# A change to a kernel

A Trainium2 kernel in Tile for eight cores. Each change is traced through the code before it is run; then its result is given, and at the end why.

## The inputs

From the reference program:

~~~python
D_MODEL = 1024
BATCH = 1
SEQ = 512
DEPTH = 2
GRID_W = 64
CTX_LEN = 256
N_MIXERS = 2
N_SSD_LAYERS = (DEPTH + 1) // 2
N_POOL_LAYERS = DEPTH // 2
EPS = 1e-6
SSD_D_INNER = 2 * D_MODEL
SSD_HEAD_DIM = 64
SSD_HEADS = SSD_D_INNER // SSD_HEAD_DIM
SSD_GROUPS = 8
SSD_HPG = SSD_HEADS // SSD_GROUPS
SSD_STATE = 128
SSD_CONV = 5
SSD_CHUNK = 128
SSD_BC_DIM = SSD_GROUPS * SSD_STATE
SSD_CONV_DIM = SSD_D_INNER + 2 * SSD_BC_DIM
SSD_IN_DIM = SSD_D_INNER + SSD_CONV_DIM + 2 * SSD_HEADS
POOL_WINDOWS = (2, 4, 8, 16)
POOL_GROUPS = len(POOL_WINDOWS)
POOL_GROUP_DIM = D_MODEL // POOL_GROUPS
PEER_HEADS = 8
PEER_NKEYS = 128
PEER_EXPERTS = PEER_NKEYS * PEER_NKEYS
PEER_DKEY = 256
PEER_HALF = PEER_DKEY // 2
PEER_TOPK = 16
PEER_BLOCK = 128
kernel_name = 'hybrid_ssd_pool_peer_dit'
~~~

The reference program's inputs, by name, type and shape, before any split over the cores:

~~~text
x: bfloat16 [1, 512, 1024]
c: bfloat16 [1, 1024]
ctx: bfloat16 [1, 256, 1024]
c_ctx: bfloat16 [1024]
mod_w: bfloat16 [2, 1024, 6144]
mod_b: bfloat16 [2, 6144]
norm_w: bfloat16 [2, 2, 1024]
ssd_in_w: bfloat16 [1, 1024, 6208]
ssd_conv_w: bfloat16 [1, 5, 4096]
ssd_conv_b: bfloat16 [1, 4096]
ssd_dt_bias: bfloat16 [1, 2, 32]
ssd_a_log: bfloat16 [1, 2, 32]
ssd_d: bfloat16 [1, 32]
ssd_norm_w: bfloat16 [1, 2048]
ssd_out_w: bfloat16 [1, 2048, 1024]
pool_w: bfloat16 [1, 4, 256, 256]
pool_scale: bfloat16 [1, 1024]
peer_q_w: bfloat16 [2, 1024, 2048]
peer_keys: bfloat16 [2, 8, 2, 128, 128]
peer_u: bfloat16 [2, 16384, 1024]
peer_v: bfloat16 [2, 16384, 1024]
final_norm_w: bfloat16 [1024]
~~~

## The kernel

This version passes the check below. Parts that the changes do not touch are left out, as marked.

~~~python
import numpy as np
import ml_dtypes
import concourse.bass as bass
from concourse import mybir
from contextlib import ExitStack
BF = mybir.dt.bfloat16
F32 = mybir.dt.float32
U32 = mybir.dt.uint32
I32 = mybir.dt.int32
AF = mybir.ActivationFunctionType
OP = mybir.AluOpType
AX = mybir.AxisListType
RG = [list(range(8))]
EPS = 1e-6
ds = bass.ds
NPB = ml_dtypes.bfloat16
RECTS = ((0, 1, 16), (1, 2, 8), (2, 4, 5), (4, 8, 3), (8, 16, 1))
NC = 54
def input_shard_spec():
    a = ("core_a", "core_b", "hbm")
    return {
        "peer_u": (None, a, None),
# ... lines 23 to 33 left out
def _consts():
# ... lines 35 to 47 left out
    iot = np.tile(np.repeat(127.0 - np.arange(128, dtype=np.float32), 16)[None], (128, 1))
    rank = np.tile(np.repeat(15.0 - np.arange(16, dtype=np.float32), 16)[None], (128, 1))
# ... lines 50 to 55 left out
    ci = np.tile(np.array(codes, np.int32)[None], (128, 1))
    pt = np.zeros((8, 64, 4, 8, 64), np.float32)
    for g, k in enumerate((2, 4, 8, 16)):
        lo = k // 2
        hi = k - 1 - lo
        def win(n):
            m = np.zeros((n, n), np.float32)
            for t in range(n):
                a, b = max(t - lo, 0), min(t + hi + 1, n)
                m[t, a:b] = 1.0 / (b - a)
            return m
        rw, cw = win(8), win(64)
# ... lines 68 to 70 left out
    io = np.concatenate([iot, rank], 1)
    sd = np.stack([ident[:, (r % 2) * 64:(r % 2) * 64 + 64] for r in range(8)])
    return sd.astype(NPB), cb.astype(NPB), cb2.astype(NPB), io.astype(NPB), cf, ci, pt.reshape(8, 64, 2048).astype(NPB)
def _body(tc, ins, outs, dbg=None):
    nc = tc.nc
    V, S, G, T, SY = nc.vector, nc.scalar, nc.gpsimd, nc.tensor, nc.sync
    if dbg is None:
        def _nodbg(*a):
            pass
        dbg = _nodbg
    pid = nc.partition_id()
    sd_np, cb_np, cb2_np, io_np, cf_np, ci_np, pt_np = _consts()
    sd_d = nc.inline_tensor(sd_np, name="k_sd")
    cb_d = nc.inline_tensor(cb_np, name="k_cb")
    cb2_d = nc.inline_tensor(cb2_np, name="k_cb2")
    io_d = nc.inline_tensor(io_np, name="k_io")
    cf_d = nc.inline_tensor(cf_np, name="k_cf")
    ci_d = nc.inline_tensor(ci_np, name="k_ci")
# ... lines 89 to 93 left out
    with cp as cpool, wp as wpool, pp as psum:
        def mm_ps(shape=(128, 512), dt=F32, tag="mm", bufs=4):
            return psum.tile(list(shape), dt, name=tag, tag=tag, bufs=bufs)
        def tp_ps(shape, dt=BF):
            return psum.tile(list(shape), dt, name="tp", tag="tp", bufs=2)
        def sm_ps(shape, dt=F32):
            return psum.tile(list(shape), dt, name="sm", tag="sm", bufs=2)
        cb = cpool.tile([128, 256], BF, name="cb")
        identb = cb[:, 0:128]
        onesb = cb[:, 128:256]
        io = cpool.tile([128, 2304], BF, name="io")
        iot = io[:, 0:2048].rearrange("p (n t) -> p n t", t=16)
        rank = io[:, 2048:2304].rearrange("p (a k) -> p a k", k=16)
        ci = cpool.tile([128, 128 + NC], I32, name="ci")
        vc = cpool.tile([128, 44], F32, name="vc")
        vc2 = cpool.tile([128, 42], F32, name="vc2")
        selid = cpool.tile([128, 64], BF, name="selid")
        epst = cpool.tile([128, 2], F32, name="epst")
        V.memset(epst[:], EPS)
        mall0 = cpool.tile([128, 8, 12], F32, name="mall0")
        mall1 = cpool.tile([128, 8, 6], F32, name="mall1")
        xT = cpool.tile([128, 8, 64], F32, name="xT")
        def nw(l, n):
            return vc[:, (l * 2 + n) * 8:(l * 2 + n) * 8 + 8]
        m0v = mall0[:].rearrange("p r (f v) -> p (r f) v", v=2)
        m1v = mall1[:].rearrange("p r f -> p (r f)")
        def mcol(l, c):
            return m0v[:, c * 8:c * 8 + 8, 0] if l == 0 else m1v[:, c * 8:c * 8 + 8]
        def rsqrt(pool, ap, scale, shape, tg):
            m_ = pool.tile(shape, F32, name="rq_m" + tg)
            S.activation(m_[:], ap, AF.Sqrt, bias=epst[0:shape[0], 0:1], scale=scale)
            V.reciprocal(out=m_[:], in_=m_[:])
            return m_
        def warm_sqrt(ap):
            S.activation(epst[0:1, 1:2], ap, AF.Sqrt, bias=epst[0:1, 0:1], scale=0.0)
        UT = wpool.tile([128, 8, 2048], BF, name="UT")
        QW = wpool.tile([128, 2, 8, 256], BF, name="QW")
        KT = wpool.tile([128, 4, 128], BF, name="KT")
        NU = 12
        W = {}
        nosync = mybir.DependencyInfo(mybir.DependencyClass.NoSync, mybir.DependencyReason.DATA)
        def load_v(l, gate):
            VW = W["pool"].tile([128, 16, 1024], BF, name="VW", tag="VW")
            W["V"] = VW
            vv = ins["peer_v"][l].rearrange("(e p) d -> p e d", p=128)
            V.tensor_copy(VW[0:1, :, 0:1].rearrange("p (a b) c -> p a (b c)", b=2)[:, :, 0:1], gate.unsqueeze(1).to_broadcast([1, 8, 1]))
            for j in range(8):
                SY.dma_start(out=VW[:, j * 2:(j + 1) * 2, :], in_=vv[:, j * 2:(j + 1) * 2, :])
        def un_tile(gate=None):
            un = wpool.tile([128, 1024], BF, name="un", bufs=NU)
            if gate is not None:
                V.tensor_copy(un[0:1, 0:1], gate)
            return un
        def load_qk(gate):
            kn = un_tile(gate)
            SY.dma_start(out=kn[:, 0:512].rearrange("p (a c) -> p a c", a=4), in_=ins["peer_keys"].rearrange("l h k n c -> n (l h k) c"))
            kp = tp_ps([128, 4, 128])
            for i in range(4):
                T.transpose(kp[:, i, :], kn[:, i * 128:(i + 1) * 128], identb)
            S.copy(KT[:], kp[:])
            V.tensor_copy(selid[0:1, 0:1], gate)
            SY.dma_start(out=selid[:], in_=sd_d[ds(pid, 1), :, :].rearrange("o p t -> (o p) t"))
            qv = ins["peer_q_w"].rearrange("l (k p) n -> l p k n", p=128)
            for l in range(2):
                V.tensor_copy(QW[0:1, l, 0, 0:1], gate)
                SY.dma_start(out=QW[:, l], in_=qv[l])
        def load_u(l, es, gate=None, after=None):
            uv = ins["peer_u"][l].rearrange("(e p) d -> p e d", p=128)
            for e in es:
                un = un_tile(gate)
                SY.dma_start(out=un[:], in_=uv[:, e, :])
                up = tp_ps([128, 8, 128])
                for k in range(8):
                    t_ = T.transpose(up[:, k, :], un[:, k * 128:(k + 1) * 128], identb)
                    if k == 0 and after is not None:
                        tc.add_manual_dep(t_.ins, after.ins.name, nosync, reason="fills the gaps of the critical path")
                if e % 2 == 0:
                    S.copy(UT[:, :, e * 128:(e + 1) * 128], up[:])
                else:
                    V.tensor_copy(UT[:, :, e * 128:(e + 1) * 128], up[:])
        def tok_rstd(pool):
            sq = pool.tile([128, 8, 64], BF, name="sq")
            S.activation(sq[:], xT[:], AF.Square)
            ss = sm_ps([64, 1])
            for k in range(8):
                T.matmul(ss[:], lhsT=sq[:, k, :], rhs=onesb[:, 0:1], start=(k == 0), stop=(k == 7))
            return rsqrt(pool, ss[:], 1.0 / 1024, [64, 1], "t")
        def rms_mod(l, n, pool, shift_c, scale_c, fill=None):
            sq = pool.tile([128, 8, 64], BF, name="sq")
            S.activation(sq[:], xT[:], AF.Square)
            gs = pool.tile([128, 8], F32, name="gs")
            V.scalar_tensor_tensor(out=gs[:], in0=mcol(l, scale_c), scalar=1.0, in1=nw(l, n), op0=OP.add, op1=OP.mult)
            xg = pool.tile([128, 8, 64], F32, name="xg")
# ... lines 187 to 192 left out
            hb = pool.tile([128, 8, 64], BF, name="hb")
# ... lines 194 to 198 left out
        with tc.sbuf_pool(name="ssd", bufs=1) as sp:
            cf = sp.tile([128, 528], F32, name="cf")
            identf, trif, ntrif, onesf = (cf[:, i * 128:(i + 1) * 128] for i in range(4))
            cb2 = sp.tile([128, 256], BF, name="cb2")
            mask2 = (cb2[:, 0:128], cb2[:, 128:256])
            ow = sp.tile([128, 2, 1024], BF, name="ow")
            hvr = sp.tile([1, 20], BF, name="hvr")
            dl = sp.tile([128, 8, 128], BF, name="dl")
            dr = sp.tile([128, 2, 4, 128], BF, name="dr")
            ee = sp.tile([128, 8, 512], BF, name="ee")
            dgd = sp.tile([128, 2, 128], BF, name="dgd")
            mw1 = sp.tile([128, 8, 768], BF, name="mw1")
            dts = sp.tile([128, 6, 8], F32, name="dts")
            dtw = sp.tile([128, 6, 8], F32, name="dtw")
            wu = sp.tile([128, 3, 6, 8], F32, name="wu")
            cx = sp.tile([128, 4, 512], BF, name="cx")
            cctx = sp.tile([128, 3, 256], BF, name="cctx")
            sz = sp.tile([128, 2, 512], BF, name="sz")
            xo = sp.tile([64, 1024], BF, name="xo")
            with tc.sbuf_pool(name="ssdb", bufs=1) as sb:
                iw = sb.tile([128, 8, 768], BF, name="iw")
                iwd = sb.tile([128, 8, 64], BF, name="iwd")
                wv = ins["ssd_in_w"][0].rearrange("(k p) n -> p k n", p=128)
                hT = sb.tile([128, 8, 768], BF, name="hT")
                with tc.sbuf_pool(name="ssda", bufs=1) as sa:
                    xin = sa.tile([128, 6, 1024], BF, name="xin")
                    mw = sa.tile([128, 8, 768], BF, name="mw")
                    crow = sa.tile([16, 128], BF, name="crow")
                    vrow = sa.tile([44, 128], BF, name="vrow")
                    vrow2 = sa.tile([42, 128], BF, name="vrow2")
# ... lines 229 to 246 left out
                    ssq = sb.tile([128, 6], F32, name="ssq")
                    sqs = []
                    for t in range(6):
                        sqd = sa.tile([128, 1024], BF, name="sqd", bufs=2)
# ... lines 251 to 258 left out
                    scb = sp.tile([128, 2, 8], BF, name="scb")
# ... lines 260 to 268 left out
                    me = sp.tile([128, 6, 2], F32, name="me")
                    me_i = V.tensor_tensor(out=me[:], in0=me_ps[:], in1=vc[:, 32:38].unsqueeze(2).to_broadcast([128, 6, 2]), op=OP.add)
                    tc.add_manual_dep(sqs[0].ins, me_i.ins.name, nosync, reason="modulation arrives first")
                    gm_ = me[0:1, 0, 0:1]
                    for o in (256, 512, 640):
                        V.tensor_copy(iw[0:1, 0, o:o + 1], gm_)
                    V.tensor_copy(vrow2[0:1, 0:1], gm_)
                    with tc.collective(replica_groups=RG, shared_outs=[mall0[:]], sems=1) as cc:
                        (rv,) = cc.sems
                        inc = cc.remote_dma_broadcast_einops(mall0[:], me[:].rearrange("p f v -> p (f v)"), remote_sem=rv, repeat="R p f -> S p R f")
                        cc.wait_inc(rv, inc, acquire=[mall0[:]])
                    dg = sa.tile([128, 6, 128], BF, name="dg")
                    for (a, b) in ((0, 4), (4, 6)):
                        rsx = rsqrt(sb, ssq[:, a:b], 1.0 / 1024, [128, b - a], "x%d" % a)
                        for t in range(a, b):
                            V.tensor_scalar(dg[:, t], identb, rsx[:, t - a:t - a + 1], None, OP.mult)
                    hv_ps = sm_ps([128, 18])
                    T.matmul(hv_ps[:, 0:16], lhsT=onesb[0:1, :], rhs=hvr[:, 0:16], start=True, stop=True)
                    for hh in range(2):
                        T.matmul(hv_ps[hh * 64:hh * 64 + 64, 16:18], lhsT=onesb[0:1, 0:64], rhs=hvr[:, 16 + hh:20:2], start=True, stop=True)
                    hv = sp.tile([128, 18], F32, name="hv")
                    V.tensor_copy(hv[:], hv_ps[:])
                    for j in range(2):
                        V.tensor_scalar(dgd[:, j], identb, hv[:, 16 + j:17 + j], None, OP.mult)
                    iwdt = sb.tile([128, 8, 2, 4], BF, name="iwdt")
                    G.tensor_copy(iwdt[:], iwd[:].rearrange("p k (d h) -> p k d h", d=2)[:, :, :, ds(pid * 4, 4)])
                    SY.dma_start(out=iw[:, :, 512:640], in_=wv[:, :, ds(pid * 128 + 4096, 128)])
                    SY.dma_start(out=iw[:, :, 640:768], in_=wv[:, :, ds(pid * 128 + 5120, 128)])
                    SY.dma_start(out=iw[:, :, 256:512], in_=wv[:, :, ds(pid * 256 + 2048, 256)])
                    cbias = ins["ssd_conv_b"].rearrange("o (a p) -> (o a) p", p=128)
                    cw = ins["ssd_conv_w"][0].rearrange("k (a p) -> k a p", p=128)
                    SY.dma_start(out=vrow2[0:2, :], in_=cbias[ds(pid * 2, 2), :])
                    SY.dma_start(out=vrow2[2:4, :], in_=cbias[16:32, :].rearrange("(b q) p -> q b p", q=8)[ds(pid, 1), :, :].rearrange("q b p -> (q b) p"))
                    for m, off in enumerate((pid * 2, pid * 2 + 1, pid + 16, pid + 24)):
                        SY.dma_start(out=vrow2[4 + 5 * m:9 + 5 * m, :], in_=cw[:, ds(off, 1), :].rearrange("k a p -> (k a) p"))
                    SY.dma_start(out=vrow2[24:26, :], in_=ins["ssd_norm_w"].rearrange("o (a p) -> (o a) p", p=128))
                    SY.dma_start(out=vrow2[26:34, :], in_=ins["final_norm_w"].rearrange("(a p) -> a p", p=128))
                    SY.dma_start(out=vrow2[34:42, :], in_=ins["pool_scale"].rearrange("o (a p) -> (o a) p", p=128))
                    gsx = sb.tile([128, 2, 8], F32, name="gsx")
                    for v in range(2):
                        V.scalar_tensor_tensor(out=gsx[:, v], in0=m0v[:, 8:16, v], scalar=1.0, in1=nw(0, 0), op0=OP.add, op1=OP.mult)
                    gate0 = mall0[0:1, 0, 0:1]
                    V.tensor_copy(iw[0:1, 0, 0:1], gate0)
                    SY.dma_start(out=iw[:, :, 0:256], in_=wv[:, :, ds(pid * 256, 256)])
                    V.tensor_copy(xo[0:1, 0:1], gate0)
                    SY.dma_start(out=xo[:], in_=x[0, ds(pid * 64, 64), :])
                    for t_, d_ in ((cf, cf_d), (cb2, cb2_d)):
                        V.tensor_copy(t_[0:1, 0:1], gate0)
                        SY.dma_start(out=t_[:], in_=d_[:, :])
# ... lines 318 to 320 left out
                    for k in range(9):
# ... lines 322 to 334 left out
                        if k:
                            T.matmul(dp1[:], lhsT=iw[:, k - 1, 512:640], rhs=hT[:, k - 1, 0:512], start=(k == 1), stop=(k == 8))
                            T.matmul(dp2[:, 0:256], lhsT=iw[:, k - 1, 512:640], rhs=hT[:, k - 1, 512:768], start=(k == 1), stop=(k == 8))
                    dtp = sm_ps([128, 6, 8])
                    for c in range(6):
# ... lines 340 to 342 left out
                    vt2 = tp_ps([128, 42])
                    T.transpose(vt2[:], vrow2[:], identb[0:42, 0:42])
                    V.tensor_copy(vc2[:], vt2[:])
                dbg("hT", hT[:])
                V.tensor_copy(mw1[0:1, 0, 0:1], gate0)
                V.tensor_copy(mw1[0:1, 4, 0:1], gate0)
                for j in range(2):
                    SY.dma_start(out=mw1[:, j * 4:j * 4 + 4, :], in_=mwv[1, :, j * 4:j * 4 + 4, :])
                V.tensor_copy(ow[0:1, 0, 0:1], gate0)
                SY.dma_start(out=ow[:], in_=ins["ssd_out_w"][0].rearrange("(a p) n -> p a n", p=128))
                diag = sb.tile([128, 20, 128], BF, name="diag")
                for m in (2, 3, 0, 1):
                    G.tensor_tensor(out=diag[:, m * 5:m * 5 + 5], in0=identb.unsqueeze(1).to_broadcast([128, 5, 128]),
                                    in1=vc2[:, 4 + m * 5:9 + m * 5].unsqueeze(2).to_broadcast([128, 5, 128]), op=OP.mult)
                px = sb.tile([128, 4, 516], BF, name="px")
                pc = sb.tile([128, 3, 260], BF, name="pc")
# ... lines 359 to 363 left out
                S.copy(pc[:, 2, 2:258], dp2[:, 0:256])
                def proj(m, ctxp=True):
                    col = 256 + m * 128
                    p1 = mm_ps()
                    for k in range(8):
                        T.matmul(p1[:], lhsT=iw[:, k, col:col + 128], rhs=hT[:, k, 0:512], start=(k == 0), stop=(k == 7))
                    V.tensor_copy(px[:, m, 2:514], p1[:])
                    if ctxp:
                        p2 = mm_ps()
                        for k in range(8):
                            T.matmul(p2[:, 0:256], lhsT=iw[:, k, col:col + 128], rhs=hT[:, k, 512:768], start=(k == 0), stop=(k == 7))
                        return p2
                def conv(m, on_ctx):
                    p3 = mm_ps()
                    n = 256 if on_ctx else 512
                    for k in range(5):
                        T.matmul(p3[:, 0:n], lhsT=diag[:, m * 5 + k, :], rhs=pc[:, m, k:k + n] if on_ctx else px[:, m, k:k + n],
                                 start=(k == 0), stop=(k == 4))
                    S.activation(cctx[:, m, :] if on_ctx else cx[:, m, :], p3[:, 0:n], AF.Silu, bias=vc2[:, m:m + 1])
                tb_ = sb.tile([128, 6, 8], F32, name="tb_")
                e1 = sb.tile([128, 6, 8], F32, name="e1")
                ae = sb.tile([128, 8], F32, name="ae")
# ... lines 386 to 391 left out
                av = sb.tile([128, 6, 8], F32, name="av")
                V.scalar_tensor_tensor(out=av[:], in0=dts[:], scalar=-1.0, in1=ae[:].unsqueeze(1).to_broadcast([128, 6, 8]),
                                       op0=OP.mult, op1=OP.mult)
                lnd = sb.tile([128, 4, 8], F32, name="lnd")
# ... lines 396 to 400 left out
                cps = sm_ps([128, 3, 6, 8])
                T.matmul(cps[:, 0, :, 0:4], lhsT=trif, rhs=av[:, :, 0:4], start=True, stop=True)
                T.matmul(cps[:, 0, :, 4:8], lhsT=ntrif, rhs=av[:, :, 4:8], start=True, stop=True)
                T.matmul(cps[:, 1], lhsT=onesf, rhs=av[:], start=True, stop=True)
                T.matmul(cps[:, 2, 0:2, 0:4], lhsT=onesf, rhs=av[:, 4:6, 0:4], start=True, stop=True)
                T.matmul(cps[:, 2, 2:6, 0:4], lhsT=onesf, rhs=av[:, 0:4, 0:4], start=True, stop=True)
                for i in range(6):
                    T.matmul(cps[:, 2, i, 4:8], lhsT=onesf, rhs=av[:, 5 - i, 4:8], start=True, stop=True)
                csb = sb.tile([128, 3, 6, 8], F32, name="csb")
                V.tensor_copy(csb[:], cps[:])
                cs = csb[:, 0]
                csr = sb.tile([128, 2, 2, 4, 4], F32, name="csr")
                csd = cs[:, 0:4].rearrange("p c (d h) -> p d c h", d=2)
                V.tensor_copy(csr[:, :, 0], csd)
                V.tensor_tensor(out=csr[:, :, 1], in0=csd, in1=lnd[:].rearrange("p c (d h) -> p d c h", d=2), op=OP.subtract)
                V.tensor_tensor(out=wu[:, 0, :, 0:4], in0=csb[:, 1, :, 0:4], in1=cs[:, :, 0:4], op=OP.subtract)
                V.tensor_scalar(wu[:, 0, :, 4:8], cs[:, :, 4:8], -1.0, None, OP.mult)
                V.tensor_copy(wu[:, 1, :, 0:4], cs[:, :, 0:4])
                V.tensor_tensor(out=wu[:, 1, :, 4:8], in0=csb[:, 1, :, 4:8], in1=cs[:, :, 4:8], op=OP.add)
                V.tensor_copy(wu[:, 2], csb[:, 2])
                S.activation(wu[:].rearrange("p a c r -> p (a c r)"), wu[:].rearrange("p a c r -> p (a c r)"), AF.Exp)
                V.tensor_tensor(out=dtw[:], in0=wu[:, 0], in1=dts[:], op=OP.mult)
                p2 = proj(1)
                S.copy(pc[:, 1, 2:258], p2[:, 0:256])
# ... lines 425 to 427 left out
                rem = sb.tile([32, 2, 128], F32, name="rem")
                hi2 = sb.tile([32, 2, 128], BF, name="hi2")
                csp = sb.tile([96, 2, 128], BF, name="csp")
# ... lines 431 to 468 left out
                gt = sp.tile([128, 512], BF, name="gt")
# ... lines 470 to 472 left out
            with tc.sbuf_pool(name="ssdd", bufs=1, reuse_waits="tile") as sd:
                xw = sd.tile([128, 6, 2, 256], BF, name="xw")
                xt = sd.tile([128, 6, 3, 128], BF, name="xt")
                mt = sd.tile([128, 4, 512], BF, name="mt")
                sin = sd.tile([128, 2, 4, 256], BF, name="sin")
                st = sd.tile([128, 2, 256], F32, name="st")
                td = sd.tile([128, 2, 4, 256], BF, name="td")
                stv = st[:].rearrange("p d (h q) -> p (d h) q", h=4)
                def tokens(c, dirs, eng):
                    src = cx[:, :, c * 128:(c + 1) * 128] if c < 4 else cctx[:, :, (c - 4) * 128:(c - 3) * 128]
                    tpx = tp_ps([128, 3, 128])
                    for m in range(3):
                        T.transpose(tpx[:, m, :], src[:, m, :], identb)
                    S.copy(xt[:, c], tpx[:])
                    nd = len(dirs)
                    eng.tensor_tensor(out=xw[:, c, dirs[0]:dirs[0] + nd].rearrange("p d (h q) -> p d h q", h=4),
                                      in0=xt[:, c, 0:2, :].rearrange("p a b -> p (a b)").rearrange("p (h q) -> p h q", h=4).unsqueeze(1).to_broadcast([128, nd, 4, 64]),
                                      in1=dtw[:, c, dirs[0] * 4:dirs[0] * 4 + nd * 4].rearrange("p (d h) -> p d h", d=nd).unsqueeze(3).to_broadcast([128, nd, 4, 64]),
                                      op=OP.mult)
                def step(i):
                    cs_ = ([4, 5, 0, 1, 2, 3][i], 5 - i)
                    if i >= 2:
                        for d in range(2):
                            S.copy(sin[:, d, cs_[d], :], st[:, d])
                    if i == 5:
                        return
                    s_ps = mm_ps()
                    for d in range(2):
                        T.matmul(s_ps[:, d * 256:(d + 1) * 256], lhsT=xt[:, cs_[d], 2, :], rhs=xw[:, cs_[d], d, :], start=True, stop=True)
                    if i == 0:
                        V.tensor_copy(st[:].rearrange("p d q -> p (d q)"), s_ps[:])
                    else:
                        V.tensor_tensor(out=stv, in0=stv, in1=wu[:, 2, i].unsqueeze(2).to_broadcast([128, 8, 64]), op=OP.mult)
                        V.tensor_tensor(out=st[:].rearrange("p d q -> p (d q)"), in0=st[:].rearrange("p d q -> p (d q)"), in1=s_ps[:], op=OP.add)
                def off(d, c0):
                    o_ = mm_ps()
                    for c in (c0, c0 + 1):
                        T.matmul(o_[:, (c - c0) * 256:(c - c0 + 1) * 256], lhsT=cx[:, 3, c * 128:(c + 1) * 128], rhs=sin[:, d, c, :], start=True, stop=True)
                    V.tensor_tensor(out=td[:, d, c0:c0 + 2].rearrange("p c (h q) -> p c h q", h=4), in0=o_[:].rearrange("p (c h q) -> p c h q", c=2, h=4),
                                    in1=wu[:, 1, c0:c0 + 2, d * 4:d * 4 + 4].unsqueeze(3).to_broadcast([128, 2, 4, 64]), op=OP.mult)
# ... lines 513 to 518 left out
                for i in range(3):
                    step(i)
# ... lines 521 to 523 left out
                for j in range(2):
                    T.matmul(y_pss[j][:], lhsT=dgd[:, j], rhs=cx[:, j, :], start=True, stop=False)
                    for hh in range(2):
                        for c in range(4):
                            T.matmul(y_pss[j][hh * 64:hh * 64 + 64, c * 128:(c + 1) * 128], lhsT=xt[:, c, j, hh * 64:hh * 64 + 64],
                                     rhs=mt[:, 2 * j + hh, c * 128:(c + 1) * 128], start=False, stop=False)
                step(3)
                off(0, 0)
                off(1, 2)
                step(4)
                step(5)
                off(0, 2)
                off(1, 0)
                vb = sd.tile([128, 2, 512], BF, name="vb")
                vsq = sd.tile([128, 2, 512], BF, name="vsq")
# ... lines 539 to 553 left out
                ys = sd.tile([128, 8, 9, 64], BF, name="ys")
                yr = sd.tile([128, 8, 9, 64], BF, name="yr")
# ... lines 556 to 580 left out
                yo = sd.tile([128, 8, 64], F32, name="yo")
# ... lines 582 to 586 left out
                for f in range(6):
                    for k in range(8):
                        m_mm = T.matmul(m2_ps[:, f:f + 1], lhsT=mw1[:, k, f * 128:(f + 1) * 128], rhs=scb[:, 0, k:k + 1], start=(k == 0), stop=(k == 7))
                        if f + k == 0:
                            tc.add_manual_dep(m_mm.ins, o_mm.ins.name, nosync, reason="fills the gap")
                me1 = sp.tile([128, 6], F32, name="me1")
# ... lines 593 to 597 left out
        g0 = mall0[0:1, 0, 0:1]
        g1 = g0
        load_u(0, range(0, 4), g0)
        load_u(0, range(4, 9), g1, after=o_mm)
        load_qk(g1)
        stk = ExitStack()
        W["pool"] = stk.enter_context(tc.sbuf_pool(name="vw", bufs=1))
        V.tensor_copy(io[0:1, 0:1], g0)
        V.tensor_copy(ci[0:1, 0:1], g0)
        SY.dma_start(out=io[:], in_=io_d[:, :])
        SY.dma_start(out=ci[:], in_=ci_d[:, :])
        NP = 4
        TP = 64 // NP
        def peer(l, fill=None, fill2=None):
            with tc.sbuf_pool(name="peer%d" % l, bufs=1) as sp:
                hb = rms_mod(l, 1, sp, 3, 4, fill)
                dbg("hh%d" % l, hb[:])
                ha = sp.tile([128, 8, 8, 64], BF, name="ha", tag="ha")
# ... lines 616 to 621 left out
                qT = sp.tile([128, 2, 512], BF, name="qT")
# ... lines 623 to 630 left out
                sc_ = sp.tile([128, 8, 128], F32, name="sc_")
# ... lines 632 to 640 left out
                tv = sp.tile([128, 8, 16], F32, name="tv")
                for s_ in range(8):
                    tmp = sp.tile([128, 128], F32, name="tmp", bufs=2)
# ... lines 644 to 646 left out
                tic = sp.tile([128, 8, 16], I32, name="tic")
                V.tensor_scalar(tic[:], tv[:].bitcast(I32), 127, None, OP.bitwise_and)
                ce = sp.tile([128, 8, 16, 16], BF, name="ce", tag="o2", bufs=2)
                with tc.high_priority():
                    S.copy(ce[:], tic[:].unsqueeze(3).to_broadcast([128, 8, 16, 16]))
                cand = sp.tile([128, 4, NC], F32, name="cand")
# ... lines 653 to 662 left out
                top = sp.tile([128, 4, 16], F32, name="top")
                for q in range(4):
                    tmp2 = sp.tile([128, NC], F32, name="tmp2", bufs=2)
# ... lines 666 to 668 left out
                pk = sp.tile([128, 4, 16, 3], BF, name="pk")
                ex = sp.tile([128, 4, 16], F32, name="ex")
# ... lines 671 to 673 left out
                pa = sp.tile([128, 2, 64], I32, name="pa")
# ... lines 675 to 677 left out
                pab = sp.tile([128, 8, 16], BF, name="pab")
                V.tensor_copy(pab[:], pa[:].rearrange("p w (q k) -> p (w q) k", k=16))
                eq = sp.tile([128, 8, 16, 16], BF, name="eq", tag="o1", bufs=2)
# ... lines 681 to 688 left out
                zz = sp.tile([128, 4], F32, name="zz")
# ... lines 690 to 692 left out
                pks = sp.tile([128, 8, 48], BF, name="pks")
                pr = sp.tile([128, 8, 48], BF, name="pr")
# ... lines 695 to 703 left out
                tk = sp.tile([128, 3, 64], BF, name="tk")
                V.tensor_copy(tk[:], tk_ps[:])
                dbg("tk%d" % l, tk[:])
                grs = [sp.tile([128, 8, 16, TP], BF, name="gr%d" % i) for i in range(NP)]
                with tc.collective(replica_groups=RG, shared_outs=[g[:] for g in grs], sems=NP) as cc:
                    for tb in range(NP):
                        o1 = sp.tile([128, 128, 16], BF, name="o1", bufs=2)
                        o2 = sp.tile([128, 128, 16], BF, name="o2", bufs=2)
# ... lines 712 to 715 left out
                        gs = sp.tile([128, 128, TP], BF, name="gs_", bufs=2)
# ... lines 717 to 725 left out
                ga = sp.tile([128, 16, 512], BF, name="ga")
                for e in range(16):
                    ap_ = mm_ps()
                    for k in range(8):
                        a_mm = T.matmul(ap_[:], lhsT=UT[:, k, e * 128:(e + 1) * 128], rhs=ha[:, :, k, :], start=(k == 0), stop=(k == 7))
                        if e == 8 and k == 0:
                            tc.add_manual_dep(a_mm.ins, tk_mm.ins.name, nosync, reason="PE takes the selections first")
                    S.activation(ga[:, e, :], ap_[:], AF.Gelu_apprx_tanh)
                gav = ga[:].rearrange("p e (r t) -> p e r t", r=8)
                pdb = sp.tile([128, 8, 64], F32, name="pdb") if dbg.__name__ != "_nodbg" else None
                ya = sp.tile([128, NP, 8, 8, TP], BF, name="ya", tag="ha")
                yrs = [ya[:, i] for i in range(NP)]
                with tc.collective(replica_groups=RG, shared_outs=[ya[:]], sems=NP) as cc:
                    for tb in range(NP):
# ... lines 740 to 744 left out
                        ys = sp.tile([128, 8, 8, TP], BF, name="ysp", bufs=2)
# ... lines 746 to 765 left out
                for tb in range(NP):
# ... lines 767 to 772 left out
                    yo = sp.tile([128, 8, TP], F32, name="yop", bufs=2)
# ... lines 774 to 779 left out
        ptw = W["pool"].tile([64, 4, 8, 64], BF, name="ptw")
        pw = W["pool"].tile([128, 4, 2, 256], BF, name="pw")
        V.tensor_copy(ptw[0:1, 0, 0, 0:1], xT[0:1, 0, 0:1])
        V.tensor_copy(pw[0:1, 0, 0, 0:1], xT[0:1, 0, 0:1])
        SY.dma_start(out=ptw[:].rearrange("p a b c -> p (a b c)"), in_=pt_d[ds(pid, 1), :, :].rearrange("o a b -> (o a) b"))
        SY.dma_start(out=pw[:], in_=ins["pool_w"][0].rearrange("g (a p) d -> p g a d", p=128))
        peer(0, fill=lambda mm: load_u(0, range(9, 16), g1, after=mm), fill2=lambda mm: load_u(1, range(0, 4), after=mm))
        with tc.sbuf_pool(name="pool", bufs=1) as sp:
            gs = sp.tile([128, 8], F32, name="gs")
            V.scalar_tensor_tensor(out=gs[:], in0=mcol(1, 1), scalar=1.0, in1=nw(1, 0), op0=OP.add, op1=OP.mult)
            gm = sp.tile([128, 8], F32, name="gm")
            V.tensor_tensor(out=gm[:], in0=mcol(1, 2), in1=vc2[:, 34:42], op=OP.mult)
            xg = sp.tile([128, 8, 64], BF, name="xg")
            V.tensor_tensor(out=xg[:], in0=xT[:], in1=gs[:].unsqueeze(2).to_broadcast([128, 8, 64]), op=OP.mult)
            rt = tok_rstd(sp)
            z = sp.tile([64, 1024], BF, name="z")
# ... lines 796 to 805 left out
            zall = sp.tile([64, 8, 1024], BF, name="zall")
# ... lines 807 to 817 left out
            yo = sp.tile([128, 8, 64], F32, name="yoq")
# ... lines 819 to 822 left out
        peer(1, fill=lambda mm: load_u(1, range(11, 16), after=mm))
        with tc.sbuf_pool(name="fin", bufs=1) as sp:
            xg = sp.tile([128, 8, 64], BF, name="xg")
            V.tensor_tensor(out=xg[:], in0=xT[:], in1=vc2[:, 26:34].unsqueeze(2).to_broadcast([128, 8, 64]), op=OP.mult)
            rt = tok_rstd(sp)
            fas = [sp.tile([64, 8, 512], BF, name="fa%d" % h) for h in range(2)]
            with tc.collective(replica_groups=RG, shared_outs=[f[:] for f in fas], sems=2) as cc:
                for h in range(2):
# ... lines 831 to 833 left out
                    fo = sp.tile([64, 512], BF, name="fo%d" % h)
# ... lines 835 to 842 left out
        stk.close()
def kernel(tc, ins, outs):
    _body(tc, ins, outs)
~~~

## The check

Each version is built for the chip and then run in the instruction-level simulator with its race detector on. The run must end, and the outputs must be finite and agree with the reference within bounds. A version can fail by a data race, a semaphore race, a deadlock, NaN or inf, wrong values, a read of memory that it has not written, or a refusal by the build. The simulator fills memory that was never written with NaN and refuses most reads of bytes that still belong to an earlier tile. Tile gives a tile its slot at its first write; tiles of one tag take their slots in the order in which the code first writes them, while other ready work may be reordered; a deadlock over slots is found when the kernel is built.

## Change 1, to the kernel above

~~~diff
--- before.py
+++ after.py
@@ -130,6 +130,7 @@
         QW = wpool.tile([128, 2, 8, 256], BF, name="QW")
         KT = wpool.tile([128, 4, 128], BF, name="KT")
         NU = 12
+        behind = [None]
         W = {}
         nosync = mybir.DependencyInfo(mybir.DependencyClass.NoSync, mybir.DependencyReason.DATA)
         def load_v(l, gate):
@@ -139,35 +140,36 @@
             V.tensor_copy(VW[0:1, :, 0:1].rearrange("p (a b) c -> p a (b c)", b=2)[:, :, 0:1], gate.unsqueeze(1).to_broadcast([1, 8, 1]))
             for j in range(8):
                 SY.dma_start(out=VW[:, j * 2:(j + 1) * 2, :], in_=vv[:, j * 2:(j + 1) * 2, :])
-        def un_tile(gate=None):
-            un = wpool.tile([128, 1024], BF, name="un", bufs=NU)
-            if gate is not None:
-                V.tensor_copy(un[0:1, 0:1], gate)
-            return un
-        def load_qk(gate):
-            kn = un_tile(gate)
-            SY.dma_start(out=kn[:, 0:512].rearrange("p (a c) -> p a c", a=4), in_=ins["peer_keys"].rearrange("l h k n c -> n (l h k) c"))
+        def sdma(**kw):
+            d = SY.dma_start(**kw)
+            tc.add_manual_dep(d.ins, behind[0].ins.name, nosync, reason="queued behind the exchange")
+            return d
+        def un_tile():
+            return wpool.tile([128, 1024], BF, name="un", bufs=NU)
+        def load_qk():
+            kn = un_tile()
+            sdma(out=kn[:, 0:512].rearrange("p (a c) -> p a c", a=4), in_=ins["peer_keys"].rearrange("l h k n c -> n (l h k) c"))
             kp = tp_ps([128, 4, 128])
             for i in range(4):
                 T.transpose(kp[:, i, :], kn[:, i * 128:(i + 1) * 128], identb)
             S.copy(KT[:], kp[:])
-            V.tensor_copy(selid[0:1, 0:1], gate)
-            SY.dma_start(out=selid[:], in_=sd_d[ds(pid, 1), :, :].rearrange("o p t -> (o p) t"))
+            sdma(out=selid[:], in_=sd_d[ds(pid, 1), :, :].rearrange("o p t -> (o p) t"))
             qv = ins["peer_q_w"].rearrange("l (k p) n -> l p k n", p=128)
             for l in range(2):
-                V.tensor_copy(QW[0:1, l, 0, 0:1], gate)
-                SY.dma_start(out=QW[:, l], in_=qv[l])
-        def load_u(l, es, gate=None, after=None):
+                sdma(out=QW[:, l], in_=qv[l])
+        def load_u(l, es, after=None, ev=None):
             uv = ins["peer_u"][l].rearrange("(e p) d -> p e d", p=128)
             for e in es:
-                un = un_tile(gate)
-                SY.dma_start(out=un[:], in_=uv[:, e, :])
+                un = un_tile()
+                (sdma if l == 0 else SY.dma_start)(out=un[:], in_=uv[:, e, :])
                 up = tp_ps([128, 8, 128])
                 for k in range(8):
                     t_ = T.transpose(up[:, k, :], un[:, k * 128:(k + 1) * 128], identb)
                     if k == 0 and after is not None:
                         tc.add_manual_dep(t_.ins, after.ins.name, nosync, reason="fills the gaps of the critical path")
-                if e % 2 == 0:
+                if ev is not None:
+                    ev.tensor_copy(UT[:, :, e * 128:(e + 1) * 128], up[:])
+                elif e % 2 == 0:
                     S.copy(UT[:, :, e * 128:(e + 1) * 128], up[:])
                 else:
                     V.tensor_copy(UT[:, :, e * 128:(e + 1) * 128], up[:])
@@ -270,9 +272,7 @@
                     me_i = V.tensor_tensor(out=me[:], in0=me_ps[:], in1=vc[:, 32:38].unsqueeze(2).to_broadcast([128, 6, 2]), op=OP.add)
                     tc.add_manual_dep(sqs[0].ins, me_i.ins.name, nosync, reason="modulation arrives first")
                     gm_ = me[0:1, 0, 0:1]
-                    for o in (256, 512, 640):
-                        V.tensor_copy(iw[0:1, 0, o:o + 1], gm_)
-                    V.tensor_copy(vrow2[0:1, 0:1], gm_)
+                    V.tensor_copy(iw[0:1, 0, 512:513], gm_)
                     with tc.collective(replica_groups=RG, shared_outs=[mall0[:]], sems=1) as cc:
                         (rv,) = cc.sems
                         inc = cc.remote_dma_broadcast_einops(mall0[:], me[:].rearrange("p f v -> p (f v)"), remote_sem=rv, repeat="R p f -> S p R f")
@@ -282,39 +282,29 @@
                         rsx = rsqrt(sb, ssq[:, a:b], 1.0 / 1024, [128, b - a], "x%d" % a)
                         for t in range(a, b):
                             V.tensor_scalar(dg[:, t], identb, rsx[:, t - a:t - a + 1], None, OP.mult)
-                    hv_ps = sm_ps([128, 18])
-                    T.matmul(hv_ps[:, 0:16], lhsT=onesb[0:1, :], rhs=hvr[:, 0:16], start=True, stop=True)
-                    for hh in range(2):
-                        T.matmul(hv_ps[hh * 64:hh * 64 + 64, 16:18], lhsT=onesb[0:1, 0:64], rhs=hvr[:, 16 + hh:20:2], start=True, stop=True)
-                    hv = sp.tile([128, 18], F32, name="hv")
-                    V.tensor_copy(hv[:], hv_ps[:])
-                    for j in range(2):
-                        V.tensor_scalar(dgd[:, j], identb, hv[:, 16 + j:17 + j], None, OP.mult)
                     iwdt = sb.tile([128, 8, 2, 4], BF, name="iwdt")
                     G.tensor_copy(iwdt[:], iwd[:].rearrange("p k (d h) -> p k d h", d=2)[:, :, :, ds(pid * 4, 4)])
-                    SY.dma_start(out=iw[:, :, 512:640], in_=wv[:, :, ds(pid * 128 + 4096, 128)])
-                    SY.dma_start(out=iw[:, :, 640:768], in_=wv[:, :, ds(pid * 128 + 5120, 128)])
-                    SY.dma_start(out=iw[:, :, 256:512], in_=wv[:, :, ds(pid * 256 + 2048, 256)])
+                    behind[0] = SY.dma_start(out=iw[:, :, 512:640], in_=wv[:, :, ds(pid * 128 + 4096, 128)])
+                    sdma(out=iw[:, :, 640:768], in_=wv[:, :, ds(pid * 128 + 5120, 128)])
+                    sdma(out=iw[:, :, 256:512], in_=wv[:, :, ds(pid * 256 + 2048, 256)])
                     cbias = ins["ssd_conv_b"].rearrange("o (a p) -> (o a) p", p=128)
                     cw = ins["ssd_conv_w"][0].rearrange("k (a p) -> k a p", p=128)
-                    SY.dma_start(out=vrow2[0:2, :], in_=cbias[ds(pid * 2, 2), :])
-                    SY.dma_start(out=vrow2[2:4, :], in_=cbias[16:32, :].rearrange("(b q) p -> q b p", q=8)[ds(pid, 1), :, :].rearrange("q b p -> (q b) p"))
+                    sdma(out=vrow2[0:2, :], in_=cbias[ds(pid * 2, 2), :])
+                    sdma(out=vrow2[2:4, :], in_=cbias[16:32, :].rearrange("(b q) p -> q b p", q=8)[ds(pid, 1), :, :].rearrange("q b p -> (q b) p"))
                     for m, off in enumerate((pid * 2, pid * 2 + 1, pid + 16, pid + 24)):
-                        SY.dma_start(out=vrow2[4 + 5 * m:9 + 5 * m, :], in_=cw[:, ds(off, 1), :].rearrange("k a p -> (k a) p"))
-                    SY.dma_start(out=vrow2[24:26, :], in_=ins["ssd_norm_w"].rearrange("o (a p) -> (o a) p", p=128))
-                    SY.dma_start(out=vrow2[26:34, :], in_=ins["final_norm_w"].rearrange("(a p) -> a p", p=128))
-                    SY.dma_start(out=vrow2[34:42, :], in_=ins["pool_scale"].rearrange("o (a p) -> (o a) p", p=128))
+                        sdma(out=vrow2[4 + 5 * m:9 + 5 * m, :], in_=cw[:, ds(off, 1), :].rearrange("k a p -> (k a) p"))
+                    sdma(out=vrow2[24:26, :], in_=ins["ssd_norm_w"].rearrange("o (a p) -> (o a) p", p=128))
+                    sdma(out=vrow2[26:34, :], in_=ins["final_norm_w"].rearrange("(a p) -> a p", p=128))
+                    sdma(out=vrow2[34:42, :], in_=ins["pool_scale"].rearrange("o (a p) -> (o a) p", p=128))
                     gsx = sb.tile([128, 2, 8], F32, name="gsx")
                     for v in range(2):
                         V.scalar_tensor_tensor(out=gsx[:, v], in0=m0v[:, 8:16, v], scalar=1.0, in1=nw(0, 0), op0=OP.add, op1=OP.mult)
                     gate0 = mall0[0:1, 0, 0:1]
                     V.tensor_copy(iw[0:1, 0, 0:1], gate0)
-                    SY.dma_start(out=iw[:, :, 0:256], in_=wv[:, :, ds(pid * 256, 256)])
-                    V.tensor_copy(xo[0:1, 0:1], gate0)
-                    SY.dma_start(out=xo[:], in_=x[0, ds(pid * 64, 64), :])
+                    behind[0] = SY.dma_start(out=iw[:, :, 0:256], in_=wv[:, :, ds(pid * 256, 256)])
+                    sdma(out=xo[:], in_=x[0, ds(pid * 64, 64), :])
                     for t_, d_ in ((cf, cf_d), (cb2, cb2_d)):
-                        V.tensor_copy(t_[0:1, 0:1], gate0)
-                        SY.dma_start(out=t_[:], in_=d_[:, :])
+                        sdma(out=t_[:], in_=d_[:, :])
                     ms = ExitStack()
                     ms.enter_context(tc.manual_schedule(engines={mybir.EngineType.PE, mybir.EngineType.Activation}))
                     dp1, dp2 = mm_ps(), mm_ps()
@@ -335,6 +325,14 @@
                         if k:
                             T.matmul(dp1[:], lhsT=iw[:, k - 1, 512:640], rhs=hT[:, k - 1, 0:512], start=(k == 1), stop=(k == 8))
                             T.matmul(dp2[:, 0:256], lhsT=iw[:, k - 1, 512:640], rhs=hT[:, k - 1, 512:768], start=(k == 1), stop=(k == 8))
+                    hv_ps = sm_ps([128, 18])
+                    T.matmul(hv_ps[:, 0:16], lhsT=onesb[0:1, :], rhs=hvr[:, 0:16], start=True, stop=True)
+                    for hh in range(2):
+                        T.matmul(hv_ps[hh * 64:hh * 64 + 64, 16:18], lhsT=onesb[0:1, 0:64], rhs=hvr[:, 16 + hh:20:2], start=True, stop=True)
+                    hv = sp.tile([128, 18], F32, name="hv")
+                    V.tensor_copy(hv[:], hv_ps[:])
+                    for j in range(2):
+                        V.tensor_scalar(dgd[:, j], identb, hv[:, 16 + j:17 + j], None, OP.mult)
                     dtp = sm_ps([128, 6, 8])
                     for c in range(6):
                         for k in range(8):
@@ -344,12 +342,9 @@
                     T.transpose(vt2[:], vrow2[:], identb[0:42, 0:42])
                     V.tensor_copy(vc2[:], vt2[:])
                 dbg("hT", hT[:])
-                V.tensor_copy(mw1[0:1, 0, 0:1], gate0)
-                V.tensor_copy(mw1[0:1, 4, 0:1], gate0)
                 for j in range(2):
-                    SY.dma_start(out=mw1[:, j * 4:j * 4 + 4, :], in_=mwv[1, :, j * 4:j * 4 + 4, :])
-                V.tensor_copy(ow[0:1, 0, 0:1], gate0)
-                SY.dma_start(out=ow[:], in_=ins["ssd_out_w"][0].rearrange("(a p) n -> p a n", p=128))
+                    sdma(out=mw1[:, j * 4:j * 4 + 4, :], in_=mwv[1, :, j * 4:j * 4 + 4, :])
+                sdma(out=ow[:], in_=ins["ssd_out_w"][0].rearrange("(a p) n -> p a n", p=128))
                 diag = sb.tile([128, 20, 128], BF, name="diag")
                 for m in (2, 3, 0, 1):
                     G.tensor_tensor(out=diag[:, m * 5:m * 5 + 5], in0=identb.unsqueeze(1).to_broadcast([128, 5, 128]),
@@ -402,12 +397,12 @@
                 T.matmul(cps[:, 0, :, 0:4], lhsT=trif, rhs=av[:, :, 0:4], start=True, stop=True)
                 T.matmul(cps[:, 0, :, 4:8], lhsT=ntrif, rhs=av[:, :, 4:8], start=True, stop=True)
                 T.matmul(cps[:, 1], lhsT=onesf, rhs=av[:], start=True, stop=True)
-                T.matmul(cps[:, 2, 0:2, 0:4], lhsT=onesf, rhs=av[:, 4:6, 0:4], start=True, stop=True)
-                T.matmul(cps[:, 2, 2:6, 0:4], lhsT=onesf, rhs=av[:, 0:4, 0:4], start=True, stop=True)
-                for i in range(6):
-                    T.matmul(cps[:, 2, i, 4:8], lhsT=onesf, rhs=av[:, 5 - i, 4:8], start=True, stop=True)
+                T.matmul(cps[:, 2, 0:3, 0:4], lhsT=onesf, rhs=av[:, 0:3, 0:4], start=True, stop=True)
+                for i in range(3):
+                    T.matmul(cps[:, 2, i, 4:8], lhsT=onesf, rhs=av[:, 3 - i, 4:8], start=True, stop=True)
                 csb = sb.tile([128, 3, 6, 8], F32, name="csb")
-                V.tensor_copy(csb[:], cps[:])
+                V.tensor_copy(csb[:, 0:2], cps[:, 0:2])
+                V.tensor_copy(csb[:, 2, 0:3], cps[:, 2, 0:3])
                 cs = csb[:, 0]
                 csr = sb.tile([128, 2, 2, 4, 4], F32, name="csr")
                 csd = cs[:, 0:4].rearrange("p c (d h) -> p d c h", d=2)
@@ -417,8 +412,10 @@
                 V.tensor_scalar(wu[:, 0, :, 4:8], cs[:, :, 4:8], -1.0, None, OP.mult)
                 V.tensor_copy(wu[:, 1, :, 0:4], cs[:, :, 0:4])
                 V.tensor_tensor(out=wu[:, 1, :, 4:8], in0=csb[:, 1, :, 4:8], in1=cs[:, :, 4:8], op=OP.add)
-                V.tensor_copy(wu[:, 2], csb[:, 2])
-                S.activation(wu[:].rearrange("p a c r -> p (a c r)"), wu[:].rearrange("p a c r -> p (a c r)"), AF.Exp)
+                V.tensor_copy(wu[:, 2, 0:3], csb[:, 2, 0:3])
+                V.tensor_tensor(out=wu[:, 0, 4, 0:4], in0=wu[:, 0, 4, 0:4], in1=csb[:, 1, 5, 0:4], op=OP.add)
+                V.tensor_tensor(out=wu[:, 0, 5, 4:8], in0=wu[:, 0, 5, 4:8], in1=csb[:, 1, 4, 4:8], op=OP.add)
+                S.activation(wu[:].rearrange("p a c r -> p (a c r)")[:, 0:120], wu[:].rearrange("p a c r -> p (a c r)")[:, 0:120], AF.Exp)
                 V.tensor_tensor(out=dtw[:], in0=wu[:, 0], in1=dts[:], op=OP.mult)
                 p2 = proj(1)
                 S.copy(pc[:, 1, 2:258], p2[:, 0:256])
@@ -475,9 +472,7 @@
                 xt = sd.tile([128, 6, 3, 128], BF, name="xt")
                 mt = sd.tile([128, 4, 512], BF, name="mt")
                 sin = sd.tile([128, 2, 4, 256], BF, name="sin")
-                st = sd.tile([128, 2, 256], F32, name="st")
                 td = sd.tile([128, 2, 4, 256], BF, name="td")
-                stv = st[:].rearrange("p d (h q) -> p (d h) q", h=4)
                 def tokens(c, dirs, eng):
                     src = cx[:, :, c * 128:(c + 1) * 128] if c < 4 else cctx[:, :, (c - 4) * 128:(c - 3) * 128]
                     tpx = tp_ps([128, 3, 128])
@@ -489,21 +484,24 @@
                                       in0=xt[:, c, 0:2, :].rearrange("p a b -> p (a b)").rearrange("p (h q) -> p h q", h=4).unsqueeze(1).to_broadcast([128, nd, 4, 64]),
                                       in1=dtw[:, c, dirs[0] * 4:dirs[0] * 4 + nd * 4].rearrange("p (d h) -> p d h", d=nd).unsqueeze(3).to_broadcast([128, nd, 4, 64]),
                                       op=OP.mult)
+                state = [None]
                 def step(i):
-                    cs_ = ([4, 5, 0, 1, 2, 3][i], 5 - i)
-                    if i >= 2:
-                        for d in range(2):
-                            S.copy(sin[:, d, cs_[d], :], st[:, d])
-                    if i == 5:
-                        return
                     s_ps = mm_ps()
                     for d in range(2):
-                        T.matmul(s_ps[:, d * 256:(d + 1) * 256], lhsT=xt[:, cs_[d], 2, :], rhs=xw[:, cs_[d], d, :], start=True, stop=True)
-                    if i == 0:
-                        V.tensor_copy(st[:].rearrange("p d q -> p (d q)"), s_ps[:])
-                    else:
-                        V.tensor_tensor(out=stv, in0=stv, in1=wu[:, 2, i].unsqueeze(2).to_broadcast([128, 8, 64]), op=OP.mult)
-                        V.tensor_tensor(out=st[:].rearrange("p d q -> p (d q)"), in0=st[:].rearrange("p d q -> p (d q)"), in1=s_ps[:], op=OP.add)
+                        cs_ = (4, 5) if i == 0 else (i - 1,) if d == 0 else (4 - i,)
+                        for n, c in enumerate(cs_):
+                            T.matmul(s_ps[:, d * 256:(d + 1) * 256], lhsT=xt[:, c, 2, :], rhs=xw[:, c, d, :],
+                                     start=(n == 0), stop=(n == len(cs_) - 1))
+                    src = s_ps
+                    if i:
+                        st = sd.tile([128, 512], F32, name="st", bufs=2)
+                        V.tensor_tensor(out=st[:].rearrange("p (r q) -> p r q", r=8), in0=state[0].rearrange("p (r q) -> p r q", r=8),
+                                        in1=wu[:, 2, i - 1].unsqueeze(2).to_broadcast([128, 8, 64]), op=OP.mult)
+                        V.tensor_tensor(out=st[:], in0=st[:], in1=s_ps[:], op=OP.add)
+                        src = st
+                    state[0] = src[:]
+                    for d in range(2):
+                        S.copy(sin[:, d, 3 - i if d else i, :], src[:, d * 256:(d + 1) * 256])
                 def off(d, c0):
                     o_ = mm_ps()
                     for c in (c0, c0 + 1):
@@ -516,8 +514,8 @@
                 tokens(3, (1,), V)
                 tokens(1, (0, 1), G)
                 tokens(2, (0, 1), G)
-                for i in range(3):
-                    step(i)
+                step(0)
+                step(1)
                 for h in range(4):
                     V.tensor_tensor(out=mt[:, h], in0=ee[:, h], in1=gt[:], op=OP.mult)
                 y_pss = [sm_ps([128, 512]) for _ in range(2)]
@@ -527,11 +525,10 @@
                         for c in range(4):
                             T.matmul(y_pss[j][hh * 64:hh * 64 + 64, c * 128:(c + 1) * 128], lhsT=xt[:, c, j, hh * 64:hh * 64 + 64],
                                      rhs=mt[:, 2 * j + hh, c * 128:(c + 1) * 128], start=False, stop=False)
-                step(3)
+                step(2)
                 off(0, 0)
                 off(1, 2)
-                step(4)
-                step(5)
+                step(3)
                 off(0, 2)
                 off(1, 0)
                 vb = sd.tile([128, 2, 512], BF, name="vb")
@@ -595,17 +592,13 @@
                     (rv,) = cc.sems
                     inc = cc.remote_dma_broadcast_einops(mall1[:], me1[:], remote_sem=rv, repeat="R p f -> S p R f")
                     cc.wait_inc(rv, inc, acquire=[mall1[:]])
-        g0 = mall0[0:1, 0, 0:1]
-        g1 = g0
-        load_u(0, range(0, 4), g0)
-        load_u(0, range(4, 9), g1, after=o_mm)
-        load_qk(g1)
+        load_u(0, range(0, 4), ev=G)
+        load_u(0, range(4, 9), after=o_mm)
+        load_qk()
         stk = ExitStack()
         W["pool"] = stk.enter_context(tc.sbuf_pool(name="vw", bufs=1))
-        V.tensor_copy(io[0:1, 0:1], g0)
-        V.tensor_copy(ci[0:1, 0:1], g0)
-        SY.dma_start(out=io[:], in_=io_d[:, :])
-        SY.dma_start(out=ci[:], in_=ci_d[:, :])
+        sdma(out=io[:], in_=io_d[:, :])
+        sdma(out=ci[:], in_=ci_d[:, :])
         NP = 4
         TP = 64 // NP
         def peer(l, fill=None, fill2=None):
@@ -783,7 +776,7 @@
         V.tensor_copy(pw[0:1, 0, 0, 0:1], xT[0:1, 0, 0:1])
         SY.dma_start(out=ptw[:].rearrange("p a b c -> p (a b c)"), in_=pt_d[ds(pid, 1), :, :].rearrange("o a b -> (o a) b"))
         SY.dma_start(out=pw[:], in_=ins["pool_w"][0].rearrange("g (a p) d -> p g a d", p=128))
-        peer(0, fill=lambda mm: load_u(0, range(9, 16), g1, after=mm), fill2=lambda mm: load_u(1, range(0, 4), after=mm))
+        peer(0, fill=lambda mm: load_u(0, range(9, 16), after=mm), fill2=lambda mm: load_u(1, range(0, 4), after=mm))
         with tc.sbuf_pool(name="pool", bufs=1) as sp:
             gs = sp.tile([128, 8], F32, name="gs")
             V.scalar_tensor_tensor(out=gs[:], in0=mcol(1, 1), scalar=1.0, in1=nw(1, 0), op0=OP.add, op1=OP.mult)
~~~

### Trace

1. The diff, in its order.
 - `behind = [None]` is added, a Python cell with no device state.
 - `sdma` is added: an `SY.dma_start` plus a NoSync edge on `behind[0]`. `un_tile`, `load_qk` and `load_u` lose their gate copies. `load_u` gains `ev`, an engine that copies `up` (tag "tp") into `UT`.
 - The gates on `iw` shrink to column 512, and the `vrow2` gate goes.
 - The `hv_ps` block (tag "sm", bufs 2) moves past the `k` loop. `behind[0]` is set twice, and the `xo`, `cf`, `cb2` gates go.
 - The `mw1` and `ow` gates go.
 - `cps[:, 2]`, `csb[:, 2]` and `wu[:, 2]` shrink to three entries, with two additions into `wu[:, 0]`. `Exp` covers 120 columns.
 - `st` becomes a tile with bufs 2, and `step` runs for i = 0..3 instead of 0..5.
 - `load_u(0, range(0, 4), ev=G)`, `load_qk()`, and the `io`, `ci` loads go through `sdma`.
 - `peer(0)`'s fill drops `g1`.

2. `behind[0]` at first use. Could `sdma` run while the cell holds `None`? The first assignment is `behind[0] = SY.dma_start(out=iw[:, :, 512:640], ...)`, and the next line is the first `sdma`. `load_u` and `load_qk` are called only after the "ssd" pool block. The second assignment follows the `gate0` copy into `iw[0:1, 0, 0:1]`, and that DMA overwrites the gated byte, so it stays behind the exchange. Every later `sdma` names an earlier SP instruction. No edge points forwards.

3. Removed gates. Each was a one-element copy into a tile, and a DMA then overwrites that element. `vrow2` still gets rows 0:2, 2:4, then 4:9, 9:14, 14:19, 19:24, then 24:26, 26:34, 34:42. All 42 rows are written before `T.transpose(vt2[:], vrow2[:], ...)`. `selid`, `QW`, `xo`, `cf`, `cb2`, `mw1`, `ow`, `io`, `ci` are each written whole by their DMAs. The gates supplied no data that anything reads.

4. The moved `hv_ps` block. It reads `onesb` and `hvr`, and writes `hv` and `dgd`. The printed reader of `dgd` is the `y_pss` loop, which comes later. A reader of `hv` may sit in the left-out lines 386 to 391, also later than the new position. Whether lines 259 to 342 hold an earlier one is only partly visible. PE is now under `manual_schedule`, so the three matmuls stand in written order after the loop and before `dtp`. Tag "sm" then hands a slot to `hv_ps`, released by `V.tensor_copy(hv[:], hv_ps[:])`, and the next to `dtp`. The copy waits only for those matmuls, so no printed line closes a cycle.

5. State decays. Old entry i of `wu[:, 2]` was the total of forward chunk [4,5,0,1,2,3][i], or backward chunk 5 − i. New entry i − 1 is used at step i. Forward is `av[:, 0:3]`, entry i − 1 = chunk i − 1, matching `(i - 1,)`. Backward is `av[:, 3 - i, 4:8]` at entry i − 1, that is chunk 4 − i, matching `(4 - i,)`. With i = 1, 2, 3 the forward chunks are 0, 1, 2 and the backward chunks 3, 2, 1.

6. Step 0 folds both context chunks into one accumulation. Forward order was 4 then 5, so chunk 4 needs the extra decay of total 5. The line adds `csb[:, 1, 5, 0:4]` to `wu[:, 0, 4, 0:4]`, which agrees. Backward order was 5 then 4, so chunk 5 needs total 4, and the line adds `csb[:, 1, 4, 4:8]` to `wu[:, 0, 5, 4:8]`. Both additions precede `Exp`. The flat index is a·48 + c·8 + r, so 0:120 covers a = 0, a = 1 and three c's of a = 2, exactly what was written. Nothing printed reads `csb[:, 2, 3:6]` or `wu[:, 2, 3:6]`.

7. PSUM accumulation in `step(0)`. Direction 0 starts and finishes columns 0:256 before direction 1 starts columns 256:512 of the same bank. The Trainium skill's PSUM page says a starting matmul clears the written bits over the whole bank, not the data. Direction 0 is already complete, so its sums stay. Direction 1's second matmul finds its own bits set and adds.

8. `sin` slots. Step i writes forward slot i and backward slot 3 − i, for i = 0..3: every slot once. `off(0, 0)` reads slots 0 and 1 after step 2; `off(1, 2)` reads backward 2 and 3, written at steps 1 and 0. `off(0, 2)` and `off(1, 0)` follow step 3. At step 1, `state[0]` is the step 0 `s_ps`, one PSUM input beside `wu` in SBUF; the next add has `st` in SBUF and one `s_ps`. Tag "mm" has four slots, so holding one extra does not block. `st` with bufs 2 needs only the previous and the current state.

9. `ev=G`. The call `load_u(0, range(0, 4), ev=G)` reaches `ev.tensor_copy(UT[:, :, e * 128:(e + 1) * 128], up[:])` for e = 0, 1, 2, 3, with `ev` equal to `nc.gpsimd`. Where does `up` live? `up = tp_ps([128, 8, 128])`, and `tp_ps` returns `psum.tile(...)`. `T.transpose(up[:, k, :], ...)` writes it, and TensorE writes only PSUM. Shape [128, 8, 128] in bf16 is 2048 bytes, one bank. So the GpSimd copy's source is PSUM. The PSUM page of the Trainium skill states that GpSimd has no PSUM read port and that the back end's verifier rejects any GpSimd operation with a PSUM operand. The call names the engine directly, so no engine choice can reroute it.

10. Do other GpSimd operations share this trait? `G.tensor_copy(iwdt[:], iwd[:]...)` reads SBUF, the `diag` multiplies read `identb` and `vc2` in SBUF, and `tokens(..., G)` reads `xt` and `dtw` in SBUF. The earlier `load_u` used only `S.copy` and `V.tensor_copy` on `up`, so the PSUM operand on GpSimd is new. The other `load_u` calls leave `ev` at `None` and keep those two engines.

11. Weighing. The decay rewrite, the slot use and the dropped gates hold on the printed lines. The four GpSimd copies out of `up` are illegal on every schedule, and they are met at the build, before any simulated value or race. The forecast is a refusal by the build over a GpSimd operand in PSUM.

Verdict before the run: the build refuses it (chance of passing: 3 in 100).

### Result

The version was refused by the build.

~~~text
ValueError: I-968 (InstTensorCopy): ins[0], tensor 'tp_959', is in PSUM, which the Pool engine (nc.gpsimd) cannot read or write, and the compiler refuses it. Issue this instruction on nc.vector or nc.scalar, or give it a tensor in SBUF
~~~

## Why change 1 failed

Another version passed the same check. Against the failing version:

~~~diff
--- before.py
+++ after.py
@@ -592,8 +592,7 @@
                     (rv,) = cc.sems
                     inc = cc.remote_dma_broadcast_einops(mall1[:], me1[:], remote_sem=rv, repeat="R p f -> S p R f")
                     cc.wait_inc(rv, inc, acquire=[mall1[:]])
-        load_u(0, range(0, 4), ev=G)
-        load_u(0, range(4, 9), after=o_mm)
+        load_u(0, range(0, 9), after=o_mm)
         load_qk()
         stk = ExitStack()
         W["pool"] = stk.enter_context(tc.sbuf_pool(name="vw", bufs=1))
~~~

The call `load_u(0, range(0, 4), ev=G)` binds `ev` to `nc.gpsimd`. For e = 0 to 3 the branch `if ev is not None:` then issues `ev.tensor_copy(UT[:, :, e * 128:(e + 1) * 128], up[:])`. The source `up` comes from `tp_ps([128, 8, 128])`, which returns `psum.tile(...)` under the tag "tp". The operand is therefore a PSUM tile read by the Pool engine.

The message names that operand: `InstTensorCopy`, `ins[0]`, tensor `tp_959`, in PSUM, which `nc.gpsimd` "cannot read or write". Which of the four copies it is, the message does not say; the first, e = 0, is likely. The deciding rule stands in the message and in the Trainium skill's PSUM page: GpSimd has no PSUM port, and any GpSimd operation with a PSUM operand fails the verifier. In the kernel before the change, `S.copy` or `V.tensor_copy` emptied `up`, on engines that may read PSUM.

The repair replaces both calls by `load_u(0, range(0, 9), after=o_mm)`. With `ev` left at `None`, even e goes to `S.copy` and odd e to `V.tensor_copy`. That cures the fault, since no Pool instruction touches `up` any more. The same line also puts the first four blocks' transposes behind `o_mm`, which the refusal did not require.

On a chip. The build refuses this version, so no program exists and nothing reaches a chip.

The trace in hindsight. Step 9 decided it: it followed `ev=G` to `up`, `up` to `tp_ps`, and `tp_ps` to `psum.tile(...)`. Its size recounts: 8 × 128 bf16 elements are 2048 bytes, one bank. The entry mapping of step 5, the two cross terms and 120 columns of step 6, and the slots of step 8 recount correctly. Step 4 rested partly on left-out lines and said so. The refusal settles only the Pool operand. The doubts closed in steps 2 to 8 are borne out by the other version, which keeps all those edits and passed the check; that run settles nothing about the chip.

To carry over. When a change hands an evacuation copy to a caller-chosen engine, trace each operand to the pool that allocated it, and check that the engine chosen at every call can access that memory; GpSimd cannot access PSUM.
